# A change to a kernel

A Trainium2 kernel in raw Bass. Each change is traced through the code before it is run; then its result is given, and at the end why.

## The inputs

From the reference program:

~~~python
D_MODEL = 1024
BATCH = 1
SEQ = 1024
DEPTH = 2
MEM_LEN = 256
MIX_W = D_MODEL
GROUP_W = MIX_W // 4
N_FOX_HEADS = 4
N_SB_HEADS = 4
N_MLA_HEADS = 4
N_MEM_HEADS = 4
HEAD_DIM = GROUP_W // 4
MLA_Q_RANK = 256
MLA_KV_RANK = 128
MLA_NOPE = HEAD_DIM
MLA_ROPE = 32
MLA_V = GROUP_W // N_MLA_HEADS
ROPE_THETA = 10000.0
BLOCK_Q = 128
LN_EPS = 1e-5
RMS_EPS = 1e-6
FOX_FORGET_BIAS_INIT = 3.0
DEEPNORM_ALPHA = (2 * DEPTH) ** 0.25
DEEPNORM_BETA = (8 * DEPTH) ** -0.25
SPLIT_SIZES = (GROUP_W, GROUP_W, GROUP_W, N_FOX_HEADS,
               GROUP_W, GROUP_W, GROUP_W,
               MLA_Q_RANK, MLA_KV_RANK, MLA_ROPE,
               GROUP_W,
               MIX_W)
IN_COLS = sum(SPLIT_SIZES)
DEPTH_2 = 1
HEAD_DIM_2 = 64
ATTN_GROUPS = ((128, 1), (512, 4), (2048, 16))
ATTN_HEADS_PER_GROUP = 4
ATTN_HEADS = ATTN_HEADS_PER_GROUP * len(ATTN_GROUPS)
ATTN_WIDTH = ATTN_HEADS * HEAD_DIM_2
ATTN_OUT_WIDTH = ATTN_HEADS_PER_GROUP * HEAD_DIM_2
ATTN_BLOCK = 128
def setup_inputs(seed=0):
    out = dict(first_inputs(seed))
    for name, value in second_inputs(seed + 1).items():
        if name != "x":
            out[name + "_2"] = value
    return out
def setup_inputs(seed=0):
    import zlib
    import numpy as np
    out = dict(_drawn_inputs(seed))
    spreads = {}
    factors = {'mem': 3.482,
     'mem_ln_g': 8.0,
     'mem_ln_b': 8.0,
     'b_forget': 64.0,
     'mla_q_norm_g': 8.0,
     'w_mla_q_up': 3.08,
     'mla_kv_norm_g': 8.0,
     'w_mem_kv': 3.199,
     'norm_mix_post_2': 3.861,
     'norm_ffn_pre_2': 3.501,
     'norm_ffn_post_2': 4.11,
     'iclr_a0_2': 5.992,
     'k_k_2': 2.959,
     'k_a_2': 2.832,
     'gn_w_2': 3.976,
     'gn_b_2': 8.0}
    for name, (base, spread) in spreads.items():
        noise = np.random.default_rng([zlib.crc32(name.encode()), seed]).standard_normal(out[name].shape)
        drawn = base * np.exp(spread * noise) if base else spread * noise
        out[name] = __import__('jax').numpy.asarray(drawn.astype(out[name].dtype))
    for name, factor in factors.items():
        out[name] = (out[name] * factor).astype(out[name].dtype)
    return out
~~~

## The kernel

This version passes the check below. Parts that the changes do not touch are left out, as marked.

~~~python
from contextlib import ExitStack
import numpy as np
import concourse.bass as bass
from concourse import mybir
F32 = mybir.dt.float32
F32R = mybir.dt.float32r
I32 = mybir.dt.int32
ALU = mybir.AluOpType
ACT = mybir.ActivationFunctionType
AX = mybir.AxisListType
P = 128
D = 1024
S = 1024
KT = D // P
NT = S // P
# ... lines 16 to 24 left out
class Stage:
    def __init__(self, k, name):
# ... lines 27 to 29 left out
        self.before = k.stages[-1].sems if k.stages else []
# ... lines 31 to 38 left out
    def clear_previous(self, sp):
        for s in self.before:
            sp.sem_clear(s)
def loop_edge(k, weights=()):
    with k.nc.Block() as block:
        @block.sync
        def _(sp):
            if k.stages:
                k.stages[-1].clear_now(sp)
            for w in weights:
                w.clear(sp)
    while k.stages:
        k.stages.pop(0).scope.close()
class Kernel:
    def __init__(self, nc, ctx):
        self.nc, self.ctx = nc, ctx
        self.psum = ctx.enter_context(nc.psum_tensor("banks", [P, 8, HALF], F32))
        self.stages = []
        ctx.enter_context(nc.allow_non_contiguous_dma(reason="vectors of gains are laid on the partitions"))
    def sem(self, name):
        return self.ctx.enter_context(self.nc.semaphore(name))
# ... lines 60 to 66 left out
        at = self.next_place()
        value = self.sb(f"{name}_value", shape, ctx=ctx)
        return value, self.over(f"{name}_low", shape, at)
    def bank(self, b, n=HALF, p0=0, p1=P):
# ... lines 71 to 76 stand in the diff
    for i, (lhs, rhs) in enumerate(pairs):
        mm = nc.tensor.matmul(out, lhs, rhs, start=(i == 0), stop=(i == len(pairs) - 1))
    return mm
class SemaphoreGroup:
    def __init__(self, sems):
        self.sems = sems
    def clear(self, sp):
        for s in self.sems:
            sp.sem_clear(s)
class Weights:
# ... lines 87 to 95 left out
    def clear(self, sp):
        for s in self.loaded:
            sp.sem_clear(s)
class SplitWeights:
# ... lines 100 to 124 left out
    def clear(self, sp):
        for s in self.loaded:
            sp.sem_clear(s)
def split_gemm(nc, out, pairs, first=True, last=True):
# ... lines 129 to 134 left out
def split_transpose_stage(k, name, src, high, low, scale=None, shift=None, store=None, prefetch=(), splits=(), w=None):
# ... lines 136 to 139 left out
    def place(x, g):
        return x[:, g // 2, (g % 2) * HALF:(g % 2 + 1) * HALF]
    with nc.Block() as block:
        @block.sync
        def _(sp):
            st.clear_previous(sp)
            for c in prefetch:
# ... lines 147 to 151 left out
        def _(pe):
            for g in range(2 * KT):
# ... lines 154 to 156 left out
                for i in range(4):
                    t = 4 * (g % 2) + i
                    mm = nc.tensor.transpose(k.psum[:, g % 8, i * P:(i + 1) * P], src(t)[:, c * P:(c + 1) * P], k.ident[:])
                mm.then_inc(turned, 1)
        @block.scalar
        def _(act):
            for g in range(2 * KT):
                c = g // 2
                act.wait_ge(turned, g + 1)
                if scale is None:
                    nc.scalar.copy(place(value, g), k.bank(g % 8)).then_inc(scaled, 1)
                else:
                    nc.scalar.activation(place(value, g), k.bank(g % 8), ACT.Identity, scale=scale[:, c:c + 1],
                                         bias=shift[:, c:c + 1]).then_inc(scaled, 1)
        @block.gpsimd
        def _(pool):
            if splits:
                w.split(pool, splits, st.sem("weights_rounded"), st.sem("weights_split"))
        @block.vector
        def _(dve):
            for g in range(2 * KT):
                dve.wait_ge(scaled, g + 1)
                nc.vector.tensor_copy(place(high, g), place(value, g)).then_inc(rounded, 1)
                dve.wait_ge(rounded, g + 1)
                nc.vector.tensor_tensor(place(low, g), place(value, g), place(high, g), ALU.subtract).then_inc(split, 1)
# ... lines 182 to 283 left out
            nc.vector.tensor_tensor(acc, acc, self.sums[:, 2 * (j % 2) + 1, :], ALU.add).then_inc(self.multiplied, 1)
            if j:
                finish(j - 1)
        finish(CONDITION_CHUNKS - 1)
# ... lines 288 to 294 stand in the diff
        rider.take(st)
    products, rounded, split = (st.sem(n) for n in ("products_done", "weights_rounded", "weights_split"))
    evac = {"dve": st.sem("dve_evacuated"), "act": st.sem("act_evacuated")}
    last_of = {}
    order = {"dve": [], "act": []}
    for g, (c, shape, pairs, who, _) in enumerate(groups):
        last_of[c] = g
        order[who].append(g)
    def region(g):
        p0, p1, n = groups[g][1]
        return k.psum[p0:p1, first + g % nbanks, 0:n]
    with nc.Block() as block:
        @block.sync
        def _(sp):
            st.clear_previous(sp)
            for s in clear:
# ... lines 311 to 313 left out
            if rider:
                rider.sync_first(sp)
# ... lines 316 to 323 left out
            if rider:
                rider.sync_middle(sp)
            for c in prefetch:
# ... lines 327 to 329 left out
            if rider:
                rider.sync_last(sp)
# ... lines 332 to 334 left out
        def _(pe):
            seen = set()
            for g, (c, shape, pairs, who, _) in enumerate(groups):
                if c is not None and c not in seen:
                    seen.add(c)
                    if c in splits:
                        pe.wait_ge(split, splits.index(c) + 1)
                    else:
                        pe.wait_ge(w.loaded[c], 16)
                if g >= nbanks:
                    former = groups[g - nbanks][3]
                    pe.wait_ge(evac[former], order[former].index(g - nbanks) + 1)
                gemm(nc, region(g), pairs).then_inc(products, 1)
# ... lines 348 to 353 stand in the diff
                dve.wait_ge(*first_dve)
            if lead_dve:
                lead_dve(dve)
            if rider:
                rider.multiply(dve)
            for i, g in enumerate(order["dve"]):
                if tails_after and i == tails_after[0]:
                    tail(dve, evac["dve"], i, evac["act"], tails_after[1], st)
                dve.wait_ge(products, g + 1)
                groups[g][4](region(g)).then_inc(evac["dve"], 1)
            if tail and not tails_after:
                tail(dve, evac["dve"], len(order["dve"]), evac["act"], len(order["act"]), st)
            elif tail and tails_after[0] == len(order["dve"]):
                tail(dve, evac["dve"], len(order["dve"]), evac["act"], tails_after[1], st)
        @block.scalar
        def _(act):
            if lead_act:
                lead_act(act)
            for i, g in enumerate(order["act"]):
                if tails_after and i == tails_after[1]:
                    tail_act(act, evac["dve"], tails_after[0], evac["act"], i, st)
                act.wait_ge(products, g + 1)
                groups[g][4](region(g)).then_inc(evac["act"], 1)
            if tail_act and not tails_after:
                tail_act(act, evac["dve"], len(order["dve"]), evac["act"], len(order["act"]), st)
        @block.gpsimd
        def _(pool):
            if lead_pool:
                lead_pool(pool, st)
            if splits:
# ... lines 384 to 386 left out
                w.split(pool, splits, rounded, split, used)
                pool.wait_ge(split, len(splits))
            if tail_pool:
                tail_pool(pool, evac["dve"], len(order["dve"]), evac["act"], len(order["act"]), st)
# ... lines 391 to 396 left out
def transpose_stage(k, name, src, dst, channel_tiles, scale=None, shift=None, prefetch=(), w=None):
# ... lines 398 to 400 left out
    evac = {"dve": st.sem("dve_evacuated"), "act": st.sem("act_evacuated")}
    n = 2 * channel_tiles
    with nc.Block() as block:
        @block.sync
        def _(sp):
            st.clear_previous(sp)
            for c in prefetch:
                w.load(sp, c)
        @block.tensor
        def _(pe):
            for g in range(n):
                c, half = g // 2, g % 2
                if g >= 8:
                    pe.wait_ge(evac["dve" if g % 2 else "act"], (g - 8) // 2 + 1)
                for i in range(4):
                    t = 4 * half + i
                    mm = nc.tensor.transpose(k.psum[:, g % 8, i * P:(i + 1) * P], src(t)[:, c * P:(c + 1) * P], k.ident[:])
                mm.then_inc(turned, 1)
        @block.vector
        def _(dve):
            for g in range(1, n, 2):
# ... lines 422 to 424 left out
                if scale is None:
                    nc.vector.tensor_copy(out, k.bank(g % 8)).then_inc(evac["dve"], 1)
                else:
                    nc.vector.tensor_scalar(out, k.bank(g % 8), scale[:, c:c + 1],
                                            shift[:, c:c + 1] if shift is not None else 0.0,
                                            ALU.mult, ALU.add).then_inc(evac["dve"], 1)
        @block.scalar
        def _(act):
            for g in range(0, n, 2):
                c = g // 2
                out = dst[:, c, 0:HALF]
                act.wait_ge(turned, g + 1)
                if scale is None:
                    nc.scalar.copy(out, k.bank(g % 8)).then_inc(evac["act"], 1)
# ... lines 439 to 444 stand in the diff
    names = ("scores_done", "abs_ready", "exp_ready", "log_ready", "softplus_ready", "tails_summed", "diagonal_ready", "weights_ready",
             "block_summed", "kept_ready", "summed", "added", "faded", "masked")
    (scores_done, abs_ready, exp_ready, log_ready, softplus_ready, tails, diagonal_ready, weights_ready,
     block_summed, kept_ready, summed, added, faded, masked) = (st.sem(n) for n in names)
    units = [(p, half, b) for p in range(2) for half in range(2) for b in range(4 * half + 4)]
    N = len(units)
    first = [max(0, P * b - HALF * half) for p, half, b in units]
    diagonal = [b >= 4 * half for p, half, b in units]
    n_diagonal = [sum(diagonal[:u + 1]) for u in range(N)]
    half_rows = (slice(0, 64), slice(64, P))
    values_done, values_moved = st.sem("value_products_done"), st.sem("values_moved")
    faded_before = [sum(1 for x in units[:u + 1] if x[2]) for u in range(N)]
# ... lines 457 to 465 left out
    with nc.Block() as block:
        @block.sync
        def _(sp):
            st.clear_previous(sp)
            sp.wait_ge(values_done, len(late))
            w.load(sp, late_load)
        @block.tensor
        def _(pe):
            def do_scores(u):
                if u >= 3:
                    pe.wait_ge(weights_ready, u - 2)
                p, half, b = units[u]
                for e in range(2):
                    mm = nc.tensor.matmul(z(u)[:, e, :], kt[half_rows[e], p, b * P:(b + 1) * P],
# ... lines 480 to 485 stand in the diff
                                          skip_group_check=True)
                mm.then_inc(tails, 1)
                if u == 0:
# ... lines 489 to 495 left out
            def do_sum(u):
# ... lines 497 to 502 left out
                for e in range(2):
                    mm = nc.tensor.matmul(k.psum[half_rows[e], 7, first[u]:HALF], values(2 * p + e, b), part(p_bufs, u)[:, e, :],
                                          start=True, stop=True)
                mm.then_inc(summed, 1)
            for it in range(N + 2):
                if it < N:
                    do_scores(it)
                if it == 1:
                    for i, (t, pairs, dst) in enumerate(late):
                        gemm(nc, late_place(k, i), pairs).then_inc(values_done, 1)
                if 1 <= it <= N:
# ... lines 514 to 517 left out
        def _(pool):
            if splits:
                w.split(pool, splits, st.sem("weights_rounded"), st.sem("weights_split"))
        @block.scalar
        def _(act):
# ... lines 523 to 533 left out
            def exponent(u):
                act.wait_ge(tails, u + 1)
                if diagonal[u]:
# ... lines 537 to 546 left out
            for it in range(N + 1):
                if it < N:
# ... lines 549 to 553 left out
        def _(dve):
            def softplus(u):
# ... lines 556 to 560 left out
                if diagonal[u]:
# ... lines 562 to 584 left out
            def value_moves(i):
                dve.wait_ge(values_done, i + 2)
                for n in range(i, i + 2):
                    nc.vector.tensor_copy(late[n][2], late_place(k, n)).then_inc(values_moved, 1)
            for it in range(N + 2):
                if it == 0:
                    value_moves(0)
                if it < N:
# ... lines 593 to 597 left out
                if it < N and diagonal[it]:
                    mask_diagonal(it)
CAUSAL_UNITS = (((7, 8),), ((6, 7),), ((5, 6), (1, 2)), ((4, 5), (0, 1)), ((3, 4), (2, 3)))
MEM_UNITS = tuple(tuple((t, 2) for t in range(4 * i, 4 * i + 4)) for i in range(2))
# ... lines 602 to 608 stand in the diff
             "late_values_done", "late_values_moved")
    (scores_done, masked, max_ready, exp_done, scaled, turned, moved, summed, out_moved,
     late_done, late_moved) = (st.sem(n) for n in names)
    weights, turned_buf = bufs
    units = [(p, rows) for p in range(2) for rows in pair_units]
    N = len(units)
    blocks = [sum(n for _, n in rows) for _, rows in units]
    pieces = [-(-2 * n // 4) for n in blocks]
    before = [sum(pieces[:u]) for u in range(N + 1)]
    first_col = [2 * sum(len(rows) for _, rows in units[:u]) for u in range(N)]
# ... lines 619 to 634 left out
    with nc.Block() as block:
        @block.sync
        def _(sp):
            st.clear_previous(sp)
            if late and prefetch:
                sp.wait_ge(late_done, len(late))
            for c in prefetch:
                w.load(sp, c)
        @block.tensor
        def _(pe):
            def do_scores(u):
# ... lines 646 to 648 left out
                for i, t, at, n in rows_at(u):
                    done = 0
                    while done < n:
                        size = min(n - done, 4 - (at + done) % 4)
                        for e in range(2):
                            mm = nc.tensor.matmul(slot(e, at + done, size), q(p, e, t), key(p, e, done * P, (done + size) * P),
                                                  start=True, stop=turned_part is None)
                            if turned_part is None and i == len(units[u][1]) - 1 and done + size == n:
                                mm.then_inc(scores_done, 1)
                        for e in range(2 if turned_part else 0):
                            rows, q_turned, key_turned = turned_part(p, e)
# ... lines 660 to 665 left out
            def do_turn(u):
                n = 2 * blocks[u]
                for j in range(pieces[u]):
                    c = before[u] + j
# ... lines 670 to 673 left out
                    if c >= 2:
                        pe.wait_ge(moved, c - 1)
                    for i in range(4 * j, min(4 * j + 4, n)):
                        mm = nc.tensor.transpose(k.psum[:, 4 + c % 2, i % 4 * P:(i % 4 + 1) * P],
                                                 weights[u % 2][:, i * P:(i + 1) * P], k.ident)
                    mm.then_inc(turned, 1)
            def do_sum(u):
                p = units[u][0]
                pe.wait_ge(moved, before[u + 1])
                if u == 0 and late:
                    pe.wait_ge(late_moved, len(late))
# ... lines 685 to 692 left out
            for it in range(N + 2):
                if it < N:
                    do_scores(it)
                if it == 0:
                    if late_weights is not None:
# ... lines 698 to 705 stand in the diff
        def _(pool):
            if splits:
                w.split(pool, splits, st.sem("weights_rounded"), st.sem("weights_split"))
        @block.vector
        def _(dve):
            step = Chain(st, dve, "dve_step")
            def row_max(u):
                p = units[u][0]
                for e in range(2):
                    dve.wait_ge(scores_done, 2 * u + e + 1)
                    if diagonal is not None:
                        for i, t, at, n in rows_at(u):
                            s = slot(e, at + n - 1, 1)
                            last = nc.vector.tensor_tensor(s, s, diagonal, ALU.add)
# ... lines 720 to 746 left out
            for it in range(N + 2):
                if it < N:
# ... lines 749 to 753 left out
        def _(act):
            nc.scalar.preload_act_table_set("natural_log_exp_and_others")
            def exponent(u, e):
                act.wait_ge(max_ready, 2 * u + e + 1)
                if u >= 2:
                    act.wait_ge(turned, before[u - 1])
# ... lines 760 to 763 left out
            def move(u, j):
                c = before[u] + j
# ... lines 766 to 769 left out
                nc.scalar.copy(turned_buf[u % 2][:, j * HALF:j * HALF + n], k.bank(4 + c % 2, n)).then_inc(moved, 1)
            for it in range(N + 1):
# ... lines 772 to 774 left out
                if it < N:
                    exponent(it, 0)
                    exponent(it, 1)
                if it == 0:
                    for i, (pairs, dst) in enumerate(late):
                        act.wait_ge(late_done, i // 2 * 2 + 2)
                        nc.scalar.copy(dst, late_place(k, i)).then_inc(late_moved, 1)
# ... lines 782 to 804 left out
HEAD_SCALE = 0.125
# ... lines 806 to 816 left out
    k.ident = k.consts[:, 0:P]
    k.causal_add = k.consts[:, P:2 * P]
# ... lines 819 to 838 left out
(C_FL, C_FQ, C_FK, C_FV, C_SQ, C_SK, C_SV, C_CQ, C_CKV, C_MQ, C_MK, C_MV, C_GATE, _, _, _, C_OUT, _, _, _) = CHUNKS
# ... lines 840 to 843 left out
def first_block(k, a):
    nc = k.nc
    with ExitStack() as own:
# ... lines 847 to 866 left out
        values = k.sb("values", [P, NT, 256], ctx=own)
# ... lines 868 to 907 left out
def over_columns(b, c, t, col, width, high=None, low=None):
    tok = slice(t * P, (t + 1) * P)
    high, low = (b.h_high, b.h_low) if high is None else (high, low)
    return [((high[:, i, tok], low[:, i, tok]), b.W.parts(c, i, col, col + width)) for i in range(KT)]
# ... lines 912 to 924 left out
def boundary(k, a, last, b):
# ... lines 926 to 948 left out
    if b:
        W = b.W
# ... lines 951 to 959 left out
        b.forget_here = [k.sem(f"forget_sums_here_{b.number}_{h}") for h in range(4)]
# ... lines 961 to 963 left out
    if mem:
# ... lines 965 to 967 left out
        condition, sigmoid = k.negmax[:, 0:8], k.negmax[:, 8:16]
# ... lines 969 to 979 left out
    def bank(g, n=HALF):
# ... lines 981 to 997 left out
    with nc.Block() as block:
        @block.sync
        def _(sp):
# ... lines 1001 to 1018 left out
            else:
# ... lines 1020 to 1030 left out
                W.load(sp, C_FV)
# ... lines 1032 to 1034 left out
                sp.dma_start(condition, a["c_2"][0].rearrange("(kt p) -> p kt", p=P)).then_inc(condition_here, 16)
            if b:
                sp.dma_start(forget_bias, a["b_forget"][b.number:b.number + 1].rearrange("l h -> h l")).then_inc(bias_arrived, 16)
                if last:
# ... lines 1039 to 1044 left out
                    W.load(sp, C_FV)
# ... lines 1046 to 1054 left out
                for h in range(4):
                    sp.dma_start(b.mixed[:, 2 + h, :], k.cum_home[h].partition_broadcast(P)).then_inc(b.forget_here[h], 16)
# ... lines 1057 to 1061 left out
        def _(pe):
# ... lines 1063 to 1067 left out
            def do_out(g):
# ... lines 1069 to 1072 left out
                gemm(nc, bank(g, 256), over_columns(last, C_OUT + c, t, 0, 256, last.mixed_high, last.mixed_low)).then_inc(products, 1)
            def do_turn(half, c):
# ... lines 1075 to 1078 left out
                for i in range(4):
                    mm = nc.tensor.transpose(k.psum[:, 4 + n % 4, i * P:(i + 1) * P], x[:, 4 * half + i, c * P:(c + 1) * P], k.ident)
                mm.then_inc(turned, 1)
            def do_fox(n):
# ... lines 1083 to 1086 left out
                elif kind == "value":
                    c, to, pairs = C_FV, bank(n_out + n, 256), over_columns(b, C_FV, fox[n][1], 0, 256)
# ... lines 1089 to 1091 left out
                if n < 9:
                    pe.wait_ge(w_split, (1 if last else 0) + (C_FL, C_FQ, C_FK, C_FV).index(c) + 1)
                pe.wait_ge(split, 8 if n < 9 else 16)
                gemm(nc, to, pairs).then_inc(products, 1)
            def do_mem():
                for c in range(KT):
# ... lines 1098 to 1100 left out
                    for t in range(2):
                        mm = nc.tensor.transpose(k.psum[:, 4 + c % 4, t * P:(t + 1) * P], mem_x[:, t, c * P:(c + 1) * P], k.ident)
                    mm.then_inc(mem_turned, 1)
            def turn_vectors():
                pe.wait_ge(rows_here, 16 * (len(vector_rows(a, vec_rows)) + 1))
                nc.tensor.transpose(k.psum[:, 4, 0:98], vec_rows, k.ident[0:98, 0:98]).then_inc(vec_turned, 1)
                nc.tensor.transpose(k.psum[:, 5, 0:32], mod_rows, k.ident[0:32, 0:32]).then_inc(vec_turned, 1)
            def turn_mix(n):
# ... lines 1109 to 1111 left out
                    pe.wait_ge(*mix_moved(n - 2))
                for i, t in enumerate(range(t0, t1)):
                    mm = nc.tensor.matmul(k.psum[:, 6 + n % 2, i * P:(i + 1) * P], x[:, t, c * P:(c + 1) * P], diagonals[:, t, :],
# ... lines 1115 to 1120 stand in the diff
                    turn_vectors()
                if not b and 23 <= g < 31:
                    turn_mix(g - 23)
                do_out(g)
# ... lines 1125 to 1142 left out
        def _(pool):
# ... lines 1144 to 1151 left out
            if b:
                W.split(pool, (C_FL, C_FQ, C_FK, C_FV), w_rounded, w_split, first=1 if last else 0)
        @block.vector
        def _(dve):
# ... lines 1156 to 1191 left out
            def evacuate(n):
                kind = fox[n][0]
                dve.wait_ge(products, n_out + n + 1)
                if kind == "value":
                    nc.vector.tensor_copy(b.values[:, fox[n][1], :], bank(n_out + n, 256)).then_inc(dve_evac, 1)
# ... lines 1197 to 1245 left out
            def make_diagonals(first, end):
                dve.wait_ge(rms_root, 1 if first == 0 else first - 2)
                step(nc.vector.reciprocal(rms[:, first:end], rms[:, first:end]))
                for t in range(first, end):
                    nc.vector.tensor_scalar_mul(diagonals[:, t, :], k.ident, rms[:, t:t + 1]).then_inc(diagonal_ready, 1)
# ... lines 1251 to 1340 left out
        def _(act):
# ... lines 1342 to 1349 left out
            def evacuate(n):
# ... lines 1351 to 1355 left out
                elif kind == "value":
                    nc.scalar.copy(b.values[:, fox[n][1], :], bank(n_out + n, 256)).then_inc(act_evac, 1)
# ... lines 1358 to 1418 left out
            if b:
# ... lines 1420 to 1431 left out
                if mem:
                    act.wait_ge(condition_here, 16)
                    nc.scalar.activation(sigmoid, condition, ACT.Sigmoid).then_inc(silu_ready, 1)
def first_layer(k, a, b):
    nc = k.nc
    mixed, qt, kt, W = b.mixed, b.qt, b.kt, b.W
    values = b.values
    tag = f"_{b.number}"
    def own(h, kb):
        return values[:, kb, 64 * h:64 * h + 64]
# ... lines 1442 to 1455 left out
        return lambda p, t: mixed[:, 2 * kind + p, t * P:(t + 1) * P]
    def half_of(x):
        return lambda p, e, t: x[64 * e:64 * e + 64, p, t * P:(t + 1) * P]
    def half_keys(x):
# ... lines 1460 to 1466 stand in the diff
    groups = paired(qt, C_SQ, 0, HEAD_SCALE, ("act", "act")) + paired(kt, C_SK, 0, None, ("act", "act"))
# ... lines 1468 to 1474 stand in the diff
                    [qt[:, 2, i * HALF:(i + 1) * HALF] for i in range(2)], splits=(C_CQ, C_CKV), w=W,
                    late=late_values, late_load=C_CKV)
    low_rank_stages(k, a, b, tag, condition(1))
    def turned_part(p, e):
# ... lines 1479 to 1485 stand in the diff
                       "dve", moving(nc, "dve", kt[:, tile, 0:MEM])))
# ... lines 1487 to 1493 stand in the diff
    qt, kt = b.qt, b.kt
    values = b.values
    low = kt[:].rearrange("p a s -> p (a s)")[:, 0:NT * RANKS].rearrange("p (t r) -> p t r", t=NT)
    with ExitStack() as own:
# ... lines 1498 to 1521 left out
        groups = []
        for t in range(NT):
# ... lines 1524 to 1526 left out
            groups.append((C_CQ, (0, P, 256), over_columns(b, C_CQ, t, 0, 256), "act", keep))
        for t in range(NT):
# ... lines 1529 to 1531 left out
            groups.append((C_CKV, (0, P, P), over_columns(b, C_CKV, t, 0, P), "act", keep_kv))
        for half in range(2):
            groups.append((C_CKV, (0, P, HALF), over_tokens(b, C_CKV, P, P, half),
# ... lines 1535 to 1551 left out
        project_stage(k, "latent_project" + tag, groups, W, lead_sp=lead_sp, then_wait=[(arrived, 160)], nbanks=7, rider=rider,
                      rows_after=(6, 8, 10, 12, 14, 15), tail=norm_latents, tail_act=root_latents, tails_after=(0, 2 * NT))
        latent_heads(k, b, tag, arrived, low, low_t, gain, up_q, up_kv, kr, sine, trig, turn)
def latent_heads(k, b, tag, arrived, low, low_t, gain, up_q, up_kv, kr, sine, trig, turn):
    nc = k.nc
    qt, kt, values = b.qt, b.kt, b.values
    st = Stage(k, "latent_heads" + tag)
    names = ("latents_turned", "act_latents", "dve_latents", "keys_turned", "queries_turned", "products_done", "moved", "values_done",
             "sine_ready", "cos_ready", "rope_done")
    (latents_turned, act_latents, dve_latents, keys_turned, queries_turned, products, moved, values_done,
# ... lines 1562 to 1577 left out
    with nc.Block() as block:
# ... lines 1579 to 1583 left out
        def _(pe):
# ... lines 1585 to 1591 left out
            def do_up(u):
# ... lines 1593 to 1602 left out
                if u >= 6:
                    pe.wait_ge(moved, u - 5)
                gemm(nc, k.bank(u % 6), [(w, half_of(low_t[:, i, :], half)) for w, i in stationaries(kind)]).then_inc(products, 1)
            def do_values(t):
                u = len(ups) + t
                pe.wait_ge(moved, u - 5)
# ... lines 1609 to 1611 left out
            pe.wait_ge(moved, 6)
# ... lines 1613 to 1620 left out
        def _(act):
# ... lines 1622 to 1625 left out
            for u, (kind, half) in enumerate(ups):
# ... lines 1627 to 1633 left out
                ins.then_inc(moved, 1)
            for t in range(NT):
                u = len(ups) + t
                act.wait_ge(products, u + 1)
                nc.scalar.copy(values[:, t, :], k.bank(u % 6, 256)).then_inc(moved, 1)
# ... lines 1639 to 1658 left out
def gate_stage(k, b, tag):
    nc, W = k.nc, b.W
# ... lines 1661 to 1665 left out
    with nc.Block() as block:
        @block.sync
        def _(sp):
# ... lines 1669 to 1671 left out
            for n in range(4):
                sp.wait_ge(products, 4 * (n + 1))
                W.load(sp, C_GATE + 2 + n)
        @block.tensor
        def _(pe):
            for g in range(n_groups):
                c = g // 4
                if g % 4 == 0 and c >= 2:
                    pe.wait_ge(split, c + 1)
# ... lines 1681 to 1686 stand in the diff
                if c < C_OUT + 2:
                    pool.wait_ge(products, 4 * (c - 2 - C_GATE + 1))
            W.split(pool, (C_OUT + 2, C_OUT + 3, C_GATE + 2, C_GATE + 3, C_OUT), rounded, split, used)
        def part_of(x, g):
# ... lines 1691 to 1719 left out
NCH = S // CHUNK
# ... lines 1721 to 1820 left out
WINDOW_GROUPS = 3
# ... lines 1822 to 1849 left out
def window_attention(k, qk, vt, weights, turned_buf, parts, masks, oat, clear, w_in, early, late):
# ... lines 1851 to 1855 left out
    (scores_done, max_ready, exp_done, scaled, turned, moved, summed, out_moved, log_ready,
     lse_ready, spread, lse_moved, top_ready, shares_ready, shares_summed, share_log, inverted,
     late_done, late_moved) = (st.sem(n) for n in names)
    units = [(p, g, run) for p in range(2) for g in range(3) for run in range(2)]
    N = len(units)
# ... lines 1861 to 1863 left out
    before = [sum(pieces[:u]) for u in range(N + 1)]
    low, total, logs = (k.sb(f"window_{n}", [P, N, 2, 4], ctx=k.window_scope) for n in ("row_min", "row_sum", "row_log"))
# ... lines 1866 to 1878 left out
    with nc.Block() as block:
        @block.sync
        def _(sp):
            st.clear_previous(sp)
            for s in clear:
                sp.sem_clear(s)
            sp.wait_ge(scores_done, N)
            sp.dma_start(early.h_again[:, 0:6, :], early.h_home[:, 0:6, :]).then_inc(early.h_here[0], 16)
            sp.wait_ge(scores_done, N + 4)
            sp.dma_start(early.h_again[:, 6:8, :], early.h_home[:, 6:8, :]).then_inc(early.h_here[1], 16)
            sp.wait_ge(scores_done, N + 8)
            early.pairs.load(sp, 0)
            sp.wait_ge(scores_done, 2 * N)
# ... lines 1892 to 1898 left out
        def _(pe):
# ... lines 1900 to 1909 left out
            def do_turn(u):
                n = 2 * blocks[u]
                for j in range(pieces[u]):
                    c = before[u] + j
# ... lines 1914 to 1917 left out
                    if c >= 2:
                        pe.wait_ge(moved, c - 1)
                    for i in range(4 * j, min(4 * j + 4, n)):
                        mm = nc.tensor.transpose(k.psum[:, 4 + c % 2, i % 4 * P:(i % 4 + 1) * P],
                                                 weights[u % 2][:, i * P:(i + 1) * P], k.ident)
                    mm.then_inc(turned, 1)
            def do_sum(u):
                p, g, run = units[u]
                pe.wait_ge(moved, before[u + 1])
# ... lines 1927 to 1935 left out
            def do_spread(u):
# ... lines 1937 to 1939 left out
                for i in range(4):
                    for e in range(2):
                        mm = nc.tensor.matmul(k.psum[half[e], 7, i * P:(i + 1) * P],
                                              logs[:, u, e, i:i + 1].broadcast_to([P, 64]), k.ident, start=True, stop=True)
                mm.then_inc(spread, 1)
            for it in range(N + 2):
                if it < N:
                    do_scores(it)
# ... lines 1948 to 1957 stand in the diff
            for i in range(2):
                pe.wait_ge(early.h_here[i], 16)
            pe.wait_ge(early.pairs.ready, 1)
            pe.wait_ge(exp_done, 2 * N)
# ... lines 1962 to 1964 left out
        def _(dve):
# ... lines 1966 to 2011 left out
            for it in range(N + 2):
                if it < N:
# ... lines 2014 to 2018 left out
                if it < N:
# ... lines 2020 to 2028 left out
        def _(act):
            nc.scalar.preload_act_table_set("natural_log_exp_and_others")
            def exponent(u, e):
                act.wait_ge(max_ready, 2 * u + e + 1)
                if u >= 2:
                    act.wait_ge(turned, before[u - 1])
# ... lines 2035 to 2041 left out
            def move(u, j):
                c = before[u] + j
# ... lines 2044 to 2047 left out
                nc.scalar.copy(turned_buf[u % 2][:, j * HALF:j * HALF + n], k.bank(4 + c % 2, n)).then_inc(moved, 1)
# ... lines 2049 to 2064 left out
            for it in range(N + 2):
# ... lines 2066 to 2071 left out
                if it == 0:
                    for i, (pairs, dst) in enumerate(late):
                        act.wait_ge(late_done, i // 2 * 2 + 2)
                        nc.scalar.copy(dst, late_place(k, i)).then_inc(late_moved, 1)
# ... lines 2076 to 2118 left out
W_LOW = 6
# ... lines 2120 to 2133 left out
def windows(k, a, w_in, mod, oat, scope):
# ... lines 2135 to 2149 left out
    place = k.next_place()
    assert place == k.window_weights_at
    k.sb("window_weights_place", [P, 8192], ctx=scope)
    W = k.window_w
# ... lines 2154 to 2204 left out
    with nc.Block() as block:
        @block.sync
        def _(sp):
# ... lines 2208 to 2217 left out
            for i in range(2):
                sp.wait_ge(moved, n_low + NT * (i + 1))
# ... lines 2220 to 2236 left out
        def _(pe):
            def room(g):
                if g < 4:
                    return
                pe.wait_ge(moved, g - 3 if g - 4 < n_low else min(g - 3, n_low) + max(0, g - 3 - n_values))
# ... lines 2242 to 2263 left out
            def rotate(i):
                pe.wait_ge(moved, 2 * i + 2)
# ... lines 2266 to 2271 left out
            def values(n):
# ... lines 2273 to 2291 left out
        def _(act):
# ... lines 2293 to 2296 left out
            for i in range(TILES):
                for half in range(2):
# ... lines 2299 to 2301 left out
                    if i < TILES // 2:
                        nc.scalar.mul(dst, src, -0.125).then_inc(moved, 1)
                    else:
                        nc.scalar.copy(dst, src).then_inc(moved, 1)
# ... lines 2306 to 2313 left out
            for n in range(WINDOW_GROUPS * NT - LATE_VALUES):
# ... lines 2315 to 2317 left out
                nc.scalar.copy(vt[:, VALUE_ORDER[group], t, :], k.bank(g % 4, 256)).then_inc(moved, 1)
# ... lines 2319 to 2354 left out
    late = [([((high[:, j, t * P:(t + 1) * P], k.h_low[:, j, t * P:(t + 1) * P]), W.parts(W_LOW + WINDOW_GROUPS, j, 0, 256)) for j in range(KT)],
# ... lines 2356 to 2372 left out
    first = {j: 2 + 2 * i for i, j in enumerate(J_ORDER)}
# ... lines 2374 to 2377 left out
    for it in range(-1, PAIRS + 1):
# ... lines 2379 to 2408 left out
        self.engine = [engine for *_, engine in places]
        self.count = {}
        seen = {"act": 0, "dve": 0}
        for n, engine in enumerate(self.engine):
# ... lines 2413 to 2416 left out
def rwkv(k, a, w_in, vec, oat, gates, scope):
# ... lines 2418 to 2474 left out
        n, bank = front_at(*key)
# ... lines 2476 to 2489 left out
    order = [(i + j, j ^ h) for i in range(0, NCH, 2) for h in range(2) for j in range(2)]
# ... lines 2491 to 2500 left out
    with nc.Block() as block:
# ... lines 2502 to 2759 left out
        def _(dve):
# ... lines 2761 to 2772 left out
            def shift(x, j, half, p):
                bank = wait_front(dve, j, half, p)
                mu, at = col(j, p), half * HALF
                dve.wait_ge(kept, 6 * p + 2 * J_ORDER.index(j) + half + 1)
# ... lines 2777 to 3046 left out
class Gates:
    def __init__(self, k, w_in, oat_at, wr_at, merged_at):
        kb, beyond = 1024, merged_at + 32 * 1024
        values, highs = (wr_at, beyond + 32 * kb), (wr_at + 8 * kb, beyond)
# ... lines 3051 to 3081 left out
def branches(k, a, post, post_at, oat, merged, gates, w_out):
# ... lines 3083 to 3099 left out
        return max(m for m, (chunk, _) in enumerate(units) if chunk == c) + 1
    with nc.Block() as block:
        @block.sync
        def _(sp):
# ... lines 3104 to 3106 left out
            k.window_w.clear(sp)
# ... lines 3108 to 3146 left out
        def _(pe):
# ... lines 3148 to 3158 left out
            def room(m):
                if m < 4:
                    pe.wait_ge(sigmoids_ready, GATES - 3 + m)
                else:
                    pe.wait_ge(joined, m - 3)
# ... lines 3164 to 3180 left out
                of_attention(m)
                of_rwkv(m)
            for m in range(2 * LAST, 2 * KT):
                room(m)
# ... lines 3185 to 3190 stand in the diff
                pool.wait_ge(branch_here[c % 2], 16 * (c // 2 + 1))
                if c >= 2:
                    pool.wait_ge(branches_done, done_with(c - 2))
                gates.split_branch(pool, c, branch_rounded, branch_split)
# ... lines 3195 to 3225 left out
        def _(dve):
# ... lines 3227 to 3231 left out
            for m, (c, half) in enumerate(units):
# ... lines 3233 to 3236 left out
                nc.vector.tensor_tensor(r, r, k.bank(2 * (m % 4) + 1), ALU.mult).then_inc(joined, 1)
                dve.wait_ge(joined, m + 1)
# ... lines 3239 to 3274 left out
        split_gemm(self.k.nc, self.k.bank(g), [self.up_product(g, i) for i in range(KT - 1)], last=False)
# ... lines 3276 to 3281 left out
def mix_out(k, ffn, merged, gates, mod, post):
# ... lines 3283 to 3295 left out
    with nc.Block() as block:
# ... lines 3297 to 3374 left out
        def _(dve):
# ... lines 3376 to 3386 left out
            def scale_x(t):
# ... lines 3388 to 3391 left out
                nc.vector.tensor_scalar_mul(diagonals[:, t, :], k.ident, x_rms[:, t:t + 1]).then_inc(diagonal_ready, 1)
# ... lines 3393 to 3409 left out
def feed_forward(k, ffn, post, out):
# ... lines 3411 to 3415 left out
    def ffn_part(part, which):
        first, last = which == "first", which == "last"
# ... lines 3418 to 3420 left out
        wrounded, wsplit, up_done, down_done, moved, squared, rounded, split, added = (st.sem(n) for n in names)
# ... lines 3422 to 3431 left out
        def place(x, g):
            tile, half = UP_ORDER[g]
            return x[:, tile, half * HALF:(half + 1) * HALF]
        with nc.Block() as block:
# ... lines 3436 to 3465 left out
            def _(pe):
                for g in range(2 * KT):
                    if g % 4 == 0 and g:
                        pe.wait_ge(wsplit, g // 4)
                    if g >= 4:
                        pe.wait_ge(moved, g - 3)
                    begun = KT - 1 if first and g < 2 else 0
                    split_gemm(nc, k.bank(g % 4), [ffn.up_product(g, i) for i in range(begun, KT)], first=not begun).then_inc(up_done, 1)
                for n in range(2):
                    for r in range(2):
# ... lines 3476 to 3478 left out
                        for t in (4, 5, 6, 7, 0, 1, 2, 3) if not n and not r else range(NT):
                            if not n and not r and t == 0:
                                pe.wait_ge(moved, 16)
# ... lines 3482 to 3488 left out
            def _(dve):
# ... lines 3490 to 3493 left out
                for g in range(2 * KT):
                    dve.wait_ge(moved, g + 1)
                    nc.vector.tensor_tensor(place(hid_value, g), place(hid_value, g), place(hid_value, g), ALU.mult).then_inc(squared, 1)
# ... lines 3497 to 3538 left out
            def _(act):
                def round_high(g):
                    act.wait_ge(squared, g + 1)
                    nc.scalar.copy(place(hid_high, g), place(hid_value, g)).then_inc(rounded, 1)
                for g in range(2 * KT):
                    act.wait_ge(up_done, g + 1)
                    nc.scalar.activation(place(hid_value, g), k.bank(g % 4), ACT.Relu).then_inc(moved, 1)
# ... lines 3546 to 3588 left out
~~~

## The check

Each version is built for the chip and then run in the instruction-level simulator with its race detector on. The run must end, and the outputs must be finite and agree with the reference within bounds. A version can fail by a data race, a semaphore race, a deadlock, NaN or inf, wrong values, a read of memory that it has not written, or a refusal by the build. The simulator fills memory that was never written with NaN and refuses most reads of bytes that still belong to an earlier tile. The race detector takes semaphore waits and drains, with what follows from them, as order. Queue order serves between TensorE's matmuls and transposes, except in the row-tile case below; on another engine it does not order a compute instruction's write after an earlier compute instruction's read, whatever the distance. It also counts as data races, when nothing orders them, two engines on one PSUM bank and 32-partition quadrant, reads included; two matmuls from different row tiles of one tiling mode into one bank and quadrant; and two Pool instructions in which different Q7 cores both read or both write the same 16 partitions, the cores being counted from each operand's start partition. A wait on an engine's compute instruction covers its earlier compute instructions. Most reads of SBUF or PSUM bytes last written under another tensor's name are refused, padding included.

## Change 1, to the kernel above

~~~diff
--- before.py
+++ after.py
@@ -71,6 +71,9 @@
         return self.psum[p0:p1, b, 0:n]
     def banks2(self, b):
         return self.psum[:, b:b + 2, :].rearrange("p b n -> p (b n)")
+def hold_clock(k, place, n):
+    for _ in range(n):
+        k.nc.tensor.matmul(place, k.ident, k.ident, start=True, stop=True)
 def gemm(nc, out, pairs):
     if isinstance(pairs[0][0], tuple):
         return split_gemm(nc, out, pairs)
@@ -288,7 +291,7 @@
 def project_stage(k, name, groups, w=None, loads=(), prefetch=(), tail=None, nbanks=8, first=0, tail_act=None,
                   tail_pool=None, then_wait=(), splits=(), reload=None, first_dve=None,
                   tails_after=None, lead_pool=None, tail_sp=None, clear=(), rider=None, rows_after=(), lead_sp=None,
-                  lead_dve=None, lead_act=None):
+                  lead_dve=None, lead_act=None, quiet=0):
     nc = k.nc
     st = Stage(k, name)
     if rider:
@@ -348,6 +351,10 @@
                 for j, after in enumerate(rows_after):
                     if g == after:
                         rider.sum_rows(pe, j)
+            if quiet:
+                g = len(groups) - nbanks
+                pe.wait_ge(evac[groups[g][3]], order[groups[g][3]].index(g) + 1)
+                hold_clock(k, k.psum[:, first + g % nbanks, 0:P], quiet)
         @block.vector
         def _(dve):
             if first_dve:
@@ -439,6 +446,7 @@
                 else:
                     nc.scalar.activation(out, k.bank(g % 8), ACT.Identity, scale=scale[:, c:c + 1],
                                          bias=shift[:, c:c + 1] if shift is not None else 0.0).then_inc(evac["act"], 1)
+QUIET_BLOCKS = {4: 9, 12: 8, 16: 5}
 def stick_attention(k, name, qt, kt, values, out, z_bufs, sp_bufs, p_bufs, keep_bufs, w=None, splits=(), late=(), late_load=None):
     nc = k.nc
     st = Stage(k, name)
@@ -480,6 +488,8 @@
                                           qt[half_rows[e], p, half * HALF + first[u]:(half + 1) * HALF], start=True, stop=True)
                 mm.then_inc(scores_done, 1)
             def do_tails(u):
+                if u in QUIET_BLOCKS:
+                    hold_clock(k, k.psum[:, 6, 0:first[u - 1]][:, 0:P], QUIET_BLOCKS[u])
                 pe.wait_ge(softplus_ready, u + 1)
                 for e in range(2):
                     mm = nc.tensor.matmul(logs(u)[:, e, :], k.minus_later, part(sp_bufs, u)[:, e, :], start=False, stop=True,
@@ -602,7 +612,7 @@
 def late_place(k, i):
     return k.psum[:, 6 + i // 2, i % 2 * 256:(i % 2 + 1) * 256]
 def pair_attention(k, name, bufs, q, key, value, out, pair_units, diagonal=None, bias=None, bias_here=(),
-                   prefetch=(), w=None, splits=(), turned_part=None, late=(), late_weights=None):
+                   prefetch=(), w=None, splits=(), turned_part=None, late=(), late_weights=None, quiet=(0, 0)):
     nc = k.nc
     st = Stage(k, name)
     names = ("scores_done", "masked", "max_ready", "exp_done", "scaled", "turned", "act_moved", "summed", "out_moved",
@@ -698,8 +708,13 @@
                         pe.wait_ge(w.loaded[late_weights], 16)
                     for i, (pairs, dst) in enumerate(late):
                         gemm(nc, late_place(k, i), pairs).then_inc(late_done, 1)
+                    hold_clock(k, k.psum[:, 4, 0:P], quiet[0])
                 if 1 <= it <= N:
                     do_turn(it - 1)
+                if it == 1 and quiet[1]:
+                    if late:
+                        pe.wait_ge(late_moved, len(late))
+                    hold_clock(k, k.psum[:, 7, 3 * P:4 * P], quiet[1])
                 if it >= 2:
                     do_sum(it - 2)
         @block.gpsimd
@@ -1115,6 +1130,10 @@
                                           start=True, stop=True)
                 mm.then_inc(mix_turned, 1)
             for g in range(n_out):
+                if b and g == 22:
+                    hold_clock(k, k.psum[:, 4, 0:P], 6)
+                if not b and g == 23:
+                    hold_clock(k, k.psum[:, 6, 0:P], 6)
                 if b and 22 <= g < 30:
                     do_turn(0, g - 22)
                 if not b and g == 8:
@@ -1460,7 +1479,7 @@
         return lambda p, e, c0, c1: x[64 * e:64 * e + 64, p, c0:c1]
     pair_attention(k, "fox" + tag, (weight_bufs, turned_bufs), half_of(qt), half_keys(kt), own, pair_tile(0), CAUSAL_UNITS,
                    diagonal=k.causal_add, bias=mixed[:, 2:6, :], bias_here=b.forget_here, splits=(C_SQ, C_SK), w=W,
-                   late=[(over_columns(b, C_FV, t, 0, 256), values[:, t, :]) for t in range(4, NT)])
+                   late=[(over_columns(b, C_FV, t, 0, 256), values[:, t, :]) for t in range(4, NT)], quiet=(0, 5))
     def condition(n):
         weights = [x.rearrange("p a s -> p (a s)").rearrange("p (kt c) -> p kt c", c=256) for x in (mixed[:, 4:6, :], b.scratch[:, 4:6, :])]
         return Condition(k, a, 2 * b.number + n, weights, kt[:, 3, :].rearrange("p (a c) -> p a c", c=256), qt[0:1, 3, :])
@@ -1468,7 +1487,7 @@
     for t in range(NT - 4):
         groups.append((C_SV, (0, P, 256), over_columns(b, C_SV, t, 0, 256), "act", moving(nc, "act", values[:, t, :])))
     project_stage(k, "sb_project" + tag, groups, W, loads=(C_SV,), splits=(C_SV,), prefetch=(C_CQ,),
-                  clear=b.forget_here, nbanks=7, rider=condition(0), rows_after=(3, 5, 6, 7, 9, 11))
+                  clear=b.forget_here, nbanks=7, rider=condition(0), rows_after=(3, 5, 6, 7, 9, 11), quiet=7)
     late_values = [(t, over_columns(b, C_SV, t, 0, 256), values[:, t, :]) for t in range(NT - 4, NT)]
     stick_attention(k, "sb" + tag, qt, kt, own, lambda p: mixed[:, 2 + p, :], [b.scratch[:, i, :] for i in range(2)],
                     [b.scratch[:, 2 + i, :] for i in range(2)], [b.scratch[:, 4 + i, :] for i in range(2)],
@@ -1479,7 +1498,7 @@
         h = 2 * p + e
         return slice(32 * h, 32 * h + 32), qt[:, 2, :], kt[:, 2, :]
     pair_attention(k, "mla" + tag, (weight_bufs, turned_bufs), half_of(qt), half_keys(kt), own, pair_tile(2), CAUSAL_UNITS,
-                   diagonal=k.causal_add, prefetch=(C_MQ, C_MK), splits=(C_MQ,), w=W, turned_part=turned_part)
+                   diagonal=k.causal_add, prefetch=(C_MQ, C_MK), splits=(C_MQ,), w=W, turned_part=turned_part, quiet=(12, 0))
     groups = paired(qt, C_MQ, 0, -HEAD_SCALE)
     for tile in range(2):
         groups.append((C_MK, (0, P, MEM), [(W.value(C_MK)[:, i, tile * P:(tile + 1) * P], b.memt[:, i, :]) for i in range(KT)],
@@ -1487,7 +1506,7 @@
     mem_values = [([(b.memt[:, i, t * P:(t + 1) * P], W.value(C_MV)[:, i, :]) for i in range(KT)], values[:, t, :]) for t in range(2)]
     project_stage(k, "mem_project" + tag, groups, W, loads=(C_MV,), prefetch=(C_GATE,))
     pair_attention(k, "mem" + tag, (weight_bufs, mem_turned_bufs), half_of(qt), half_keys(kt), own, pair_tile(3), MEM_UNITS,
-                   prefetch=(C_GATE + 1,), splits=(C_GATE, C_GATE + 1), w=W, late=mem_values, late_weights=C_MV)
+                   prefetch=(C_GATE + 1,), splits=(C_GATE, C_GATE + 1), w=W, late=mem_values, late_weights=C_MV, quiet=(0, 10))
     gate_stage(k, b, tag)
 def low_rank_stages(k, a, b, tag, rider):
     nc, W, layer = k.nc, b.W, b.number
@@ -1681,6 +1700,7 @@
                 if g >= 4:
                     pe.wait_ge(gated, g - 3)
                 gemm(nc, k.bank(g % 4), over_tokens(b, C_GATE + c, g // 2 % 2 * P, P, g % 2)).then_inc(products, 1)
+            hold_clock(k, k.psum[:, 4, 0:P], 12)
         @block.gpsimd
         def _(pool):
             def used(c):
@@ -1948,10 +1968,15 @@
                 if it == 0:
                     for i, (pairs, dst) in enumerate(late):
                         gemm(nc, late_place(k, i), pairs).then_inc(late_done, 1)
+                if it in (8, N):
+                    c = before[it - 1]
+                    pe.wait_ge(moved, c - 1)
+                    hold_clock(k, k.psum[:, 4 + c % 2, 0:P], 12)
                 if 1 <= it <= N:
                     do_turn(it - 1)
-                if it == 2:
+                if it == 1:
                     pe.wait_ge(late_moved, len(late))
+                    hold_clock(k, k.psum[:, 7, 0:P], 9)
                 if it >= 2:
                     do_spread(it - 2)
                     do_sum(it - 2)
@@ -3185,6 +3210,8 @@
                 of_attention(m)
             for m in range(2 * LAST, 2 * KT):
                 of_rwkv(m)
+            pe.wait_ge(joined, 2 * KT - 3)
+            hold_clock(k, k.psum[:, 0, 0:P], 20)
         @block.gpsimd
         def _(pool):
             def branch(c):
~~~

### Trace

1. The hunks in order.
 - `hold_clock` is new: n TensorE matmuls of `k.ident` by `k.ident` into a PSUM place, with no increment.
 - `project_stage` gains `quiet`: a wait on `evac`, then matmuls into bank `first + g % nbanks`, columns 0:128.
 - `QUIET_BLOCKS = {4: 9, 12: 8, 16: 5}`, and `do_tails` in `stick_attention` writes bank 6 ahead of its `softplus_ready` wait.
 - `pair_attention` gains `quiet`: bank 4 at it 0, and bank 7 columns 384:512 at it 1 after a `late_moved` wait.
 - `boundary`: bank 4 at g 22, or bank 6 at g 23.
 - Calls: fox (0, 5), sb_project 7, mla (12, 0), mem (0, 10).
 - `gate_stage`: bank 4 at the end.
 - `window_attention`: bank `4 + c % 2` at it 8 and N; the `late_moved` wait moves from it 2 to it 1, with a hold in bank 7.
 - `branches`: a wait for `joined` 13, then bank 0.

2. Are the operands legal? `k.ident` is `k.consts[:, 0:P]`, 128×128, already the TensorE operand of transposes and matmuls. Each output is 128 fp32 columns, 512 bytes in one bank, and `start=True, stop=True` overwrites. A count of 0 emits nothing. All 128 partitions, so all four quadrants of the bank, are written.

3. `project_stage`. sb_project has groups for two halves of two tiles for q and k, 8, plus NT - 4 = 4 value groups, so 12, which fits `rows_after` ending at 11. With nbanks 7, `g = 5`. Is group 5 the last user of bank 5? The next would be group 12, which does not exist. The wait `order[...].index(g) + 1` on the engine that evacuates group 5 covers that reader. The evacuation depends on `products`, already issued. No conflict and no cycle appears.

4. `pair_attention`, it 0. For mla there is no `late`; turns first enter bank `4 + c % 2` at it 1, and `move` reads that bank only after `turned`. No reader of bank 4 exists yet in the stage. At it 1, fox has four late values, in banks 6 and 7. The reader is ACT's `nc.scalar.copy(dst, late_place(k, i)).then_inc(late_moved, 1)`, and `pe.wait_ge(late_moved, len(late))` waits for all four.
 Can that wait hang? ACT makes the late copies at it 0 after two exponents, whose inputs PE issued at it 0. Nothing from a later PE trip is needed. For mem, two late values lie in bank 6 only; the hold in bank 7 precedes the first `do_sum`, which is at it 2. This place closes.

5. `window_attention`. At it 8, `c = before[7]` and the hold targets bank `4 + c % 2`. Its former piece is c - 2, and `moved >= c - 1` counts pieces 0 to c - 2. The old `do_turn` asks the same number for its first piece: `pe.wait_ge(moved, c - 1)`. At it N the arithmetic repeats with `before[N - 1]`. The wait for `late_moved` is now at it 1, after `do_turn(0)`. ACT copies the late values at it 0, from products issued at PE's it 0, so the earlier wait is reachable. `do_spread(0)`, the first printed use of bank 7 after that, comes at it 2 in TensorE order.

6. `branches`. Unit m uses banks 2·(m % 4) and the next. Bank 0 belongs to m = 0, 4, 8, 12. The printed reuse rule is `pe.wait_ge(joined, m - 3)`, so m = 12's banks are free at `joined` 13, and 2·8 - 3 = 13. The last three units use banks 2 to 7. The wait is reachable because all products were issued before it.

7. `gate_stage` and `boundary`. Gate products use `k.bank(g % 4)`, banks 0 to 3, so bank 4 has no printed user there. In `boundary`, bank 4 is next written by `do_turn(0, 0)` at g 22 and bank 6 by `turn_mix(0)` at g 23, both on TensorE after the hold. `turn_vectors` touches banks 4 and 5 only when `not b`. The definition of `bank(g)` is left out; nothing printed puts an earlier reader in these places.

8. `stick_attention`. The units run p 0: half 0, u 0 to 3; half 1, u 4 to 11; p 1: u 12 to 15, then 16 to 23. At u = 4, `first[3]` = 384; at 12, `first[11]` = 7·128 - 512 = 384; at 16, `first[15]` = 384. So each slice is bank 6, columns 0:128. The shape is legal.
 Who else uses bank 6? `z` allows three units of two heads (`if u >= 3: pe.wait_ge(weights_ready, u - 2)`), consistent with six banks. `do_sum` writes bank 7. The late values take banks 6 and 7 only at the start. That leaves bank 6 for what `block_summed` announces and `kept_ready` acknowledges, an evacuation on another engine; the lines that place it are left out. The new slice, which keeps to columns below `first[u - 1]`, indicates that unit u - 1's columns in bank 6 are still wanted at that moment.

9. Is that read over before the hold at u = 4? `do_tails(4)` runs at it 5. The visible wait of `do_scores(5)` is `weights_ready` 3, units 0 to 2. The hold stands ahead of `pe.wait_ge(softplus_ready, 5)`, so that wait orders nothing for it. `do_tails(3)`, at it 4, waited for `softplus_ready` 4, an input of unit 3's block sum and not its evacuation. If `do_sum` runs two trips behind, as the loop `range(N + 2)` indicates, the sum at it 4 is unit 2's. No printed wait covers an evacuation of unit 3's block sum.

10. Do disjoint columns excuse it? Columns 0:128 against 384:512 spare the bytes. The Trainium skill's PSUM page says that two engines in one bank and one 32-partition quadrant collide even at disjoint columns, reads included. The check counts that as a data race. The hold writes all four quadrants. The same structure recurs at u = 12 (after u = 11) and u = 16 (after u = 15). The values would survive in the simulator, since the overwritten columns lie outside the causal range.

11. Weighing. Steps 3 to 7 close on printed waits or on the order of first use. The stick hold is the one new access without its own wait, in a bank apparently evacuated by another engine, chosen by columns rather than by bank. The omitted lines could hold a wait that covers it, so some chance of passing remains. The forecast is a bank conflict in bank 6 at u = 4.

Verdict before the run: it fails with a data race (chance of passing: 36 in 100).

### Result

The version failed with a data race.

~~~text
PsumBankConflict: PSUM bank conflict (core 0): Activation READ(banks) and the earlier PE WRITE(banks) both use PSUM bank 6, partitions 0-31, and nothing orders them: the earlier instruction is PE instruction #1293 and engine Activation is only synchronized with PE instructions through #1280.
Prior Instruction I-2626 :  PE Matmult out=[dt.float32@banks_set+3072:[[4096, 128], [1, 128]]] in=[dt.float32@masks_and_identity_set:[[640, 128], [1, 128]], dt.float32@masks_and_identity_set:[[640, 128], [1, 128]]] start_tensor_calc=True stop_tensor_calc=True tile_size=(128, 128) tile_position=(0, 0) 
Current Instruction I-2967 : ACT Activation wait:S[sb_0_added]>=2 out=[dt.float32@queries_set+2944:[[4096, 128], [1, 128]]] in=[dt.float32@banks_set+3456:[[4096, 128], [1, 128]], 0, -1, 0] func=ActivationFunctionType.Exp  update:S[sb_0_kept_ready]++1
~~~

## Trying a fix

Steps 8 to 10 found this. PE #1293 is the hold at u = 4, columns 0:128 (`banks_set+3072`); ACT reads columns 384:512 (`+3456`), likely unit 3's block sum, synchronized only through #1280. The hold needs a bank whose readers are already awaited; `z(u)` after `weights_ready` is one.

~~~diff
--- before.py
+++ after.py
@@ -483,4 +483,6 @@
                 if u >= 3:
                     pe.wait_ge(weights_ready, u - 2)
+                if u - 1 in QUIET_BLOCKS:
+                    hold_clock(k, z(u)[:, 0, 0:P], QUIET_BLOCKS[u - 1])
                 p, half, b = units[u]
                 for e in range(2):
@@ -489,6 +491,4 @@
                 mm.then_inc(scores_done, 1)
             def do_tails(u):
-                if u in QUIET_BLOCKS:
-                    hold_clock(k, k.psum[:, 6, 0:first[u - 1]][:, 0:P], QUIET_BLOCKS[u])
                 pe.wait_ge(softplus_ready, u + 1)
                 for e in range(2):
~~~

The holds move to the scores of units 5, 13 and 17, into the slot that those scores overwrite, after the existing `weights_ready` wait. Readers of it wait for `scores_done`, which covers the holds. The slots are 512, 384 and 512 columns wide, so 0:128 fits, and no wait is added. Head 0 keeps the overwriting score matmul at row 0. The risks are the left-out definition of `z` and a hidden fault in a later stage. Chance of passing: 83 in 100.

The patched version passed the check.

The run confirms that the race is gone and that no other fault shows; it was not run on a chip. The patch cures the fault without a new wait: all three holds stay, now in the bank that the next scores overwrite, after `weights_ready`. It gives up their place directly before the `softplus_ready` wait, so the scores of units 5, 13 and 17 queue behind them. That `z(u)` reaches those banks, and that #1293 belongs to u = 4, rest on left-out lines.

## Why change 1 failed

The deciding rule, bank by quadrant and not by address, stands in the check and in the Trainium skill's PSUM page. Before the change no printed filler entered bank 6 between a block sum and its reader; the block sums themselves were likely kept apart by `block_summed` and `kept_ready`, in left-out lines. On a chip the overlap, where it occurs in time, raises `PSUM_COLLISION` and can spoil the read; not run.

The trace in hindsight. The forecast was right. Steps 9 and 10 decided it. The result settles step 8's guess, which rested on left-out lines: another engine does read bank 6, and it is ScalarE, in the columns that the slice's bound suggested. Step 9's two-trips-behind timing of `do_sum` also came from the loop bound alone. Recounting `first[3]`, `first[11]` and `first[15]` gives 384 each, and `joined` 13 is right. Steps 3 to 7 are upheld, as far as the simulator goes, by the patched version, which keeps those holds.

To carry over. When filler matmuls are added to a PSUM bank, check that waits or drains, directly or through what follows from them, order them against every other engine's access to that bank and quadrant; choosing unused columns does not help.
